# A change to a kernel

A Trainium2 kernel in raw Bass. Each change is traced through the code before it is run; then its result is given, and at the end why.

## The inputs

From the reference program:

~~~python
D_MODEL = 1024
BATCH = 1
SEQ = 1024
DEPTH = 2
CHUNK = 64
N_EVEN = (DEPTH + 1) // 2
N_ODD = DEPTH // 2
RMS_EPS = 1e-6
L2_EPS = 1e-6
F32 = jnp.float32
BRANCH_WIDTH = D_MODEL // 2
MIX_WIDTH = 2 * BRANCH_WIDTH
GDN_HEAD_DIM = 128
GDN_HEADS = BRANCH_WIDTH // GDN_HEAD_DIM
GDN_CONV = 4
SWA_HEAD_DIM = 64
SWA_Q_HEADS = BRANCH_WIDTH // SWA_HEAD_DIM
SWA_KV_HEADS = SWA_Q_HEADS // 4
SWA_KV_WIDTH = SWA_KV_HEADS * SWA_HEAD_DIM
SWA_WINDOW = 128
SWA_WINDOW_CHUNKS = SWA_WINDOW // CHUNK
REL_BUCKETS = 32
REL_MAX_DIST = SWA_WINDOW
S5_GROUP = 16
S5_GROUPS = BRANCH_WIDTH // S5_GROUP
S5_STATE = 64
RWKV_HEAD_DIM = 64
RWKV_HEADS = BRANCH_WIDTH // RWKV_HEAD_DIM
RWKV_DECAY_LORA = 64
RWKV_A_LORA = 64
RWKV_GN_EPS = 64e-5
RWKV_SHIFT_WIDTH = 3 * BRANCH_WIDTH + RWKV_DECAY_LORA + RWKV_A_LORA
EVEN_SIZES = (3 * BRANCH_WIDTH, GDN_HEADS, GDN_HEADS, BRANCH_WIDTH, BRANCH_WIDTH, SWA_KV_WIDTH, SWA_KV_WIDTH, BRANCH_WIDTH)
EVEN_COLS = sum(EVEN_SIZES)
~~~

The reference program's inputs, by name, type and shape:

~~~text
x: float32 [1, 1024, 1024]
even_norm: float32 [1, 1024]
even_w_in: float32 [1, 1024, 3336]
gdn_conv_w: float32 [1, 4, 1536]
gdn_a_log: float32 [1, 4]
gdn_dt_bias: float32 [1, 4]
gdn_out_norm: float32 [1, 128]
swa_q_norm: float32 [1, 64]
swa_k_norm: float32 [1, 64]
swa_sinks: float32 [1, 8]
even_w_out: float32 [1, 1024, 1024]
rel_bias: float32 [32, 8]
odd_norm: float32 [1, 1024]
odd_w_in: float32 [1, 1024, 3200]
s5_lambda_re: float32 [1, 32, 64]
s5_lambda_im: float32 [1, 32, 64]
s5_log_step: float32 [1, 32]
s5_b_re: float32 [1, 32, 64, 16]
s5_b_im: float32 [1, 32, 64, 16]
s5_c_re: float32 [1, 32, 16, 64]
s5_c_im: float32 [1, 32, 16, 64]
s5_d: float32 [1, 512]
s5_w_glu: float32 [1, 512, 1024]
rwkv_mu: float32 [1, 1664]
rwkv_w0: float32 [1, 512]
rwkv_w2: float32 [1, 64, 512]
rwkv_a0: float32 [1, 512]
rwkv_a2: float32 [1, 64, 512]
rwkv_k_k: float32 [1, 512]
rwkv_k_a: float32 [1, 512]
rwkv_r_k: float32 [1, 8, 64]
rwkv_ln_w: float32 [1, 512]
rwkv_ln_b: float32 [1, 512]
odd_w_out: float32 [1, 1024, 1024]
~~~

## The kernel

This version passes the check below. Parts that the changes do not touch are left out, as marked.

~~~python
from contextlib import ExitStack
import math
import numpy as np
import concourse.bass as bass
from concourse import mybir
F32 = mybir.dt.float32
F32R = mybir.dt.float32r
I32 = mybir.dt.int32
ALU = mybir.AluOpType
ACT = mybir.ActivationFunctionType
AX = mybir.AxisListType.X
D, T, P = 1024, 1024, 128
KT = D // P
NT = T // P
W = D // 2
WB = W // P
# ... lines 17 to 30 left out
C_PARAM = C_SUM2 + 63
# ... lines 32 to 54 left out
    for at, n, scale, eps in ((0, 8, 1, 64 * RMS_EPS), (8, 2, 1 / 64, RMS_EPS), (10, 4, 128, 128 * L2_EPS), (14, 4, 1, L2_EPS)):
# ... lines 56 to 62 left out
class Core:
    def __init__(self, nc, ctx):
        self.nc, self.ctx = nc, ctx
        self.taken = []
        self.output_stored = [nc.alloc_semaphore(name=f"output_stored{i}") for i in range(3)]
        ctx.enter_context(nc.allow_non_contiguous_dma(reason="per-channel vectors"))
        self.base = -(-nc.sbuf_base // 64) * 64
        self.areas = [(lo, hi, nc.alloc_sbuf_tensor_at(name, [P, hi - lo], F32, offset=self.base + 4 * lo))
                      for name, lo, hi in AREAS]
        self.ps = ctx.enter_context(nc.psum_tensor("banks", [P, 8, 512], F32))
    def sem(self, name, kept=False):
        handle = self.nc.alloc_semaphore(name=name)
        if not kept:
            self.taken.append(handle)
        return handle
    def old_sems(self):
        old, self.taken = self.taken, []
        return old
    def clear(self, pool, old):
        for handle in old:
            pool.sem_clear(handle)
    def release(self, old):
        for handle in old:
            self.nc.release_semaphore(handle)
# ... lines 87 to 92 left out
    def at(self, col, shape, rows=(0, P)):
        n = int(np.prod(shape))
        (lo, area), = [(lo, area) for lo, hi, area in self.areas if lo <= col and col + n <= hi]
        v = area[rows[0]:rows[1], col - lo:col - lo + n]
        if len(shape) == 1:
            return v
        names = "abcd"[:len(shape)]
        return v.rearrange(f"p ({' '.join(names)}) -> p {' '.join(names)}", **{x: s for x, s in zip(names[1:], shape[1:])})
A_CST = 0
# ... lines 102 to 104 left out
A_BIG = 4224
A_F = [20608 + 4096 * i for i in range(7)]
A_T = 49280
# ... lines 108 to 112 left out
        self.eng, self.sem, self.n = eng, sem, 0
# ... lines 114 to 120 left out
def three_passes(nc, out, w, x, start, stop):
    nc.tensor.matmul(out, w[0], x[1], start=start, stop=False)
    nc.tensor.matmul(out, w[1], x[0], start=False, stop=False)
    return nc.tensor.matmul(out, w[0], x[0], start=False, stop=stop)
def norm_transpose(co, tag, src, gain, ahead, first=False):
# ... lines 126 to 132 left out
    ident = co.at(A_CST + C_ID, (P,))
    loaded = [co.sem(f"{tag}_loaded{i}") for i in range(4)]
# ... lines 135 to 140 left out
        def _(sp):
            for i in range(NT):
                if i >= 4:
                    sp.wait_ge(turned, 2 * (i - 3))
                sp.dma_start(ring[i % 4], src[i * P:(i + 1) * P, :]).then_inc(loaded[i % 4], 16)
                if i == 0:
                    sp.dma_start(gn, gain.rearrange("(k p) -> p k", p=P)).then_inc(gained, 16)
            for to, what, sem in ahead:
                sp.dma_start(to, what).then_inc(sem, 16)
# ... lines 150 to 203 left out
        def _(pool):
            for n in range(0, 2 * NT, 2):
                pool.wait_ge(high, n + 1)
                nc.gpsimd.tensor_tensor(part(xl, n), tmp[n % 4], part(xh, n).bitcast(F32), ALU.subtract).then_inc(low_even, 1)
# ... lines 208 to 223 left out
def project_ahead(co, tag, w, blocks, small=None):
    co.weights_in = [co.sem(f"{tag}_w{i}") for i in range(3)]
    co.small_in = co.sem(f"{tag}_small_in")
    loads = [(weight_slot(co, n), w[:, blocks[n][0]:blocks[n][0] + P].rearrange("(k p) n -> p k n", p=P), co.weights_in[n]) for n in range(3)]
# ... lines 228 to 237 left out
def side_by_side(co, *programs):
# ... lines 239 to 241 left out
        def _(sp):
            in_turn(sp, *of("sync"))
        @block.tensor
        def _(pe):
            in_turn(pe, *of("tensor"))
        @block.gpsimd
        def _(pool):
            in_turn(pool, *of("gpsimd"))
        @block.scalar
        def _(act):
            in_turn(act, *of("scalar"))
        @block.vector
        def _(dve):
            in_turn(dve, *of("vector"))
# ... lines 256 to 264 left out
def project(co, tag, w, blocks, conv_w=None, small=None, mu=None, also=None, beside=None, glu=None):
    nc = co.nc
    xh, xl = co.xt
    NW = 3
    wr = [weight_slot(co, i) for i in range(NW)]
    wh, wl = co.w_parts
# ... lines 271 to 277 left out
    loaded, small_in = co.weights_in, co.small_in
    narrow = co.at(A_F[4] + 3072, (T,), (0, 8))
    spilled, gate_in = ([co.sem(f"{tag}_{x}{i}") for i in range(2)] for x in ("spilled", "gate_in"))
    cw_in, cw_half, high, low, small_high, small_low, multiplied, evacuated, convolved, tanhed, finished, small_done, small_taken, small_turned, small_out, pads, dch = (
# ... lines 282 to 285 left out
    for n, (_, kind, _) in enumerate(blocks):
# ... lines 287 to 298 left out
    co.u_spilled = spilled
    with nc.Block() as block:
# ... lines 301 to 322 left out
        def _(pe):
# ... lines 324 to 331 left out
            for n in range(NB):
# ... lines 333 to 342 left out
                if n in glu_no:
                    if glu_no[n] == 0:
                        pe.wait_ge(glu["low"], WB)
                    for k in range(WB):
                        for part in range(2):
                            for h in range(2):
                                hs, kw = slice(h * 512, (h + 1) * 512), WB * part + k
                                last = three_passes(nc, co.ps[:, 4 * part + 2 * (n % 2) + h, :], (wh[n % 2][:, kw, :], wl[n % 2][:, kw, :]),
                                                    (glu["x"][0][k][:, hs], glu["x"][1][k][:, hs]), k == 0, k == WB - 1)
                else:
                    for h in range(2):
                        hs = slice(h * 512, (h + 1) * 512)
# ... lines 355 to 360 left out
        def _(pool):
            aside = Beside(beside, "gpsimd", pool)
            for r in raw:
                nc.gpsimd.memset(r[:, 0:4], 0.0).then_inc(pads, 1)
            if small is not None:
                pool.wait_ge(small_high, 1)
                nc.gpsimd.tensor_tensor(sl.rearrange("p k n -> p (k n)"), wsmall, sh.rearrange("p k n -> p (k n)").bitcast(F32), ALU.subtract).then_inc(small_low, 1)
            for n in range(NB):
                pool.wait_ge(high, n + 1)
                nc.gpsimd.tensor_tensor(wl[n % 2], wr[n % NW], wh[n % 2].bitcast(F32), ALU.subtract).then_inc(low, 1)
                aside.upto(n)
        @block.scalar
        def _(act):
# ... lines 374 to 400 left out
            for n, (col, kind, dst) in enumerate(blocks):
# ... lines 402 to 407 left out
                else:
                    free_slot(n)
                    act.wait_ge(multiplied, n + 1)
                    if kind in ("turned", "turned_gate"):
                        to, mine = by_chunk(out), mine.rearrange("p h (c j) -> p (h c) j", j=SC8)
                    else:
                        to = out.rearrange("p (h t) -> p h t", h=2)
# ... lines 415 to 484 left out
def norm_blocks(co, tag, items, params, fetch=(), ahead=(), beside=None):
    nc = co.nc
    R, Q = 32, T // 4
    sq = [co.at(A_T + 1024 * i, (T,)) for i in range(3)]
    rows = co.at(A_T + 2048, (Q,))
    high, low = co.row_parts
    scale, eps = (co.at(A_CST + C_PARAM + 2 * params + i, (1,)) for i in range(2))
# ... lines 492 to 496 left out
    paired, squared, summed, rooted, inverted, high_r, low_r, spread, normed, gated, fetched = (co.sem(f"{tag}_{x}") for x in (
        "paired", "squared", "summed", "rooted", "inverted", "high_r", "low_r", "spread", "normed", "gated", "fetched"))
    hs = [slice(512 * h, 512 * h + 512) for h in range(2)]
# ... lines 500 to 503 left out
            def _(sp):
                for dst, src, sem in ahead:
                    sp.dma_start(dst, src).then_inc(sem, 16)
                for dst, src in fetch:
                    sp.dma_start(dst, src).then_inc(fetched, 16)
                if fetch:
                    sp.wait_ge(fetched, 16 * len(fetch))
        @block.scalar
        def _(act):
            for n, item in enumerate(items):
                if n >= 3:
                    act.wait_ge(summed, n - 2)
                nc.scalar.activation(sq[n % 3], item[0], ACT.Square).then_inc(squared, 1)
            act.wait_ge(summed, N)
            nc.scalar.activation(rows, co.ps[:, 0, 0:Q], ACT.Sqrt, bias=eps, scale=scale).then_inc(rooted, 1)
            act.wait_ge(inverted, 1)
            for q, (_, of) in enumerate(quarters):
                nc.scalar.activation(high[:, of], rows, ACT.Copy, scale=own_quarter[:, q:q + 1]).then_inc(high_r, 1)
            if beside:
                beside["scalar"](act)
        @block.gpsimd
        def _(pool):
            for n in gates:
                pool.wait_ge(squared, n + 1)
                nc.gpsimd.tensor_tensor(items[n][0], items[n][0], items[n][3], ALU.mult).then_inc(gated, 1)
            if beside:
                beside["gpsimd"](pool)
# ... lines 531 to 572 left out
def invert(co, tag, store, at, narrow=False, pace=lambda t: t):
# ... lines 574 to 588 left out
    def gpsimd(pool):
        yield pace(0)
        nc.gpsimd.memset(v, 0.0).then_inc(cleared, 1)
        pool.wait_ge(cleared, 1)
        nc.gpsimd.memset(strided(v, 0, (B + 1, B)), 1.0).then_inc(cleared, 1)
        yield pace(34)
        pool.wait_ge(x_ready, 1)
        nc.gpsimd.memset(x11[0:32, :, 32:64], 0.0).then_inc(zeroed, 1)
# ... lines 597 to 725 left out
    return dict(gpsimd=gpsimd, vector=vector, scalar=scalar, tensor=tensor)
def gdn_gates(co, a_log, dt_bias):
# ... lines 728 to 736 left out
    loaded, on_act, on_dve, on_pe, dch = (co.sem(f"gate_{x}") for x in ("loaded", "on_act", "on_dve", "on_pe", "dch"))
    with nc.Block() as block:
        @block.sync
        def _(sp):
            sp.dma_start(dtb, dt_bias.rearrange("(o h) -> o h", o=1).to_broadcast([P, HG])).then_inc(loaded, 16)
            sp.dma_start(alog, a_log.rearrange("(o h) -> o h", o=1).to_broadcast([P, HG])).then_inc(loaded, 16)
# ... lines 743 to 776 left out
        def _(pe):
            pe.wait_ge(on_dve, 3)
            nc.tensor.matmul(co.ps[:, 0, 0:N], co.at(A_CST + C_UT0, (P,)), g, start=True, stop=True).then_inc(on_pe, 1)
            nc.tensor.matmul(co.ps[:, 1, 0:N], co.at(A_CST + C_ONE, (P,)), g, start=True, stop=True).then_inc(on_pe, 1)
def gdn_chunks(co):
# ... lines 782 to 786 left out
    ident = co.at(A_CST + C_ID, (P,))
# ... lines 788 to 793 left out
    cumulated, products, clipped, decayed, grown, masked, qkd, n_made, q_scaled, turned, k_out, v_out, sliced, dch = (
# ... lines 795 to 874 left out
        def _(pool):
            for c in range(NT):
                ct = slice(c * P, (c + 1) * P)
                pool.wait_ge(decayed, c + 1)
                if c:
                    pool.wait_ge(n_made, c)
                nc.gpsimd.tensor_tensor(di, dt2(co), incl, ALU.mult).then_inc(masked, 1)
                nc.gpsimd.tensor_tensor(ds, dt2(co), strict, ALU.mult).then_inc(masked, 1)
                pool.wait_ge(grown, c + 1)
                pool.wait_ge(products, c + 1)
                nc.gpsimd.tensor_tensor(q[:, :, ct], q[:, :, ct], eg, ALU.mult).then_inc(q_scaled, 1)
# ... lines 886 to 900 left out
        def _(pool):
            nc.gpsimd.memset(S, 0.0).then_inc(zeroed, 1)
# ... lines 903 to 955 left out
        def _(act):
            for c in range(NT):
                for pair in range(2):
                    n = 2 * c + pair
                    act.wait_ge(vn_made, n + 1)
                    if c:
                        act.wait_ge(outs, n - 1)
                    nc.scalar.activation(VN[:, 2 * pair:2 * pair + 2, :], bank(1, pair), ACT.Copy).then_inc(vn_out, 1)
                for pair in range(2):
                    act.wait_ge(outs, 2 * c + pair + 1)
                    nc.scalar.activation(o[:, 2 * pair:2 * pair + 2, c * P:(c + 1) * P], bank(2, pair), ACT.Copy).then_inc(o_out, 1)
def bias_beside(co, rel_bias, early):
# ... lines 968 to 971 left out
    co.skew = nc.dram_tensor("bias_by_query", (heads, 64 * 192), F32, kind="Internal").ap()
    tabled, hotted, tabulated, skewed = (co.sem(f"bias_{x}") for x in ("tabled", "hotted", "tabulated", "skewed"))
    def sync(sp):
        yield 3
        sp.dma_start(rb, rel_bias).then_inc(tabled, 16)
        loads = early(sp)
# ... lines 978 to 989 left out
    def tensor(pe):
        yield 3
        pe.wait_ge(tabled, 16)
        nc.tensor.matmul(co.ps[0:heads, 7, 0:192], rb, co.at(A_CST + C_HOT, (192,), (0, 32)), start=True, stop=True).then_inc(hotted, 1)
    def vector(dve):
        yield 4
        dve.wait_ge(hotted, 1)
        nc.vector.tensor_copy(table, co.ps[0:heads, 7, 0:192]).then_inc(tabulated, 1)
    return dict(sync=sync, tensor=tensor, vector=vector)
def swa_prepare(co, sinks):
    nc = co.nc
    kd, vw, bias, bias0 = swa_views(co)
# ... lines 1002 to 1005 left out
    with nc.Block() as block:
        @block.sync
        def _(sp):
            for h in range(2):
                sp.dma_start(kd[64 * h:64 * h + 64, 1 - h, 64:], kb[64 - 64 * h:128 - 64 * h, :]).then_inc(moved, 16)
            for h in range(2):
                slid = co.skew.rearrange("(b h) z -> h b z", h=2)[h][:, 63:63 + 64 * 191].rearrange("b (q x) -> q b x", x=191)
                sp.dma_start(bias[64 * h:64 * h + 64, :, :], slid[:, :, 0:P]).then_inc(biased, 16)
            sp.wait_ge(moved, 16 * 4)
        @block.gpsimd
        def _(pool):
            nc.gpsimd.memset(vbp[:, 0:64], 0.0).then_inc(padded, 1)
            nc.gpsimd.memset(kd[:, :, 0:64], 0.0).then_inc(padded, 1)
        @block.tensor
        def _(pe):
            pe.wait_ge(padded, 1)
            for n in range(NC):
                last = nc.tensor.transpose(co.ps[:, 2 + n // 4, (n % 4) * P:(n % 4 + 1) * P], vbp[:, 64 * n:64 * n + P], co.at(A_CST + C_ID, (P,)))
            last.then_inc(turned, 1)
        @block.scalar
        def _(act):
            for h in range(2):
                act.dma_start(sink[64 * h:64 * h + 64, :], sinks.rearrange("(o b h) -> h o b", o=1, h=2)[h].to_broadcast([64, WB])).then_inc(moved, 16)
            act.wait_ge(turned, 1)
            nc.scalar.activation(vw.rearrange("p (b n) d -> p b (n d)", b=4), co.ps[:, 2:6, :], ACT.Copy).then_inc(vout, 1)
        @block.vector
        def _(dve):
            for h in range(2):
                nc.vector.tensor_copy(kd[64 * h:64 * h + 64, h, 64:], kb[64 * h:64 * h + 64, :]).then_inc(out1, 1)
            nc.vector.memset(bias0[:, :, 0:64], NEG).then_inc(out1, 1)
            dve.wait_ge(biased, 32)
            nc.vector.tensor_copy(bias0[:, :, 64:P], bias[:, :, 64:P]).then_inc(out1, 1)
def swa_views(co):
    kd = co.at(A_BIG + 8192, (2, T + 64))
    vw = co.at(A_BIG + 8192 + 2176, (16, P))
    bias = co.at(A_BIG + 8192 + 2176 + 2048, (WB, P))
    bias0 = co.at(A_BIG + 8192 + 2176 + 2048 + 512, (WB, P))
    return kd, vw, bias, bias0
def swa_attend(co, zb):
    nc = co.nc
    kd, vw, bias, bias0 = swa_views(co)
    qb = co.at(A_F[3], (WB, T))
    sink = co.at(A_MISC + 564, (WB,))
    ident = co.at(A_CST + C_ID, (P,))
# ... lines 1050 to 1054 left out
    scored, maxed, inverted, shifted, powered, normed, turned, pt_out, mixed, gated, dch = (
        co.sem(f"swa_{x}") for x in ("scored", "maxed", "inverted", "shifted", "powered", "normed", "turned", "pt_out", "mixed", "gated", "dch"))
# ... lines 1057 to 1059 left out
    with nc.Block() as block:
        @block.tensor
        def _(pe):
# ... lines 1063 to 1075 left out
            for n in range(steps):
# ... lines 1077 to 1085 left out
                if n >= 2:
                    pe.wait_ge(gated, n - 1)
# ... lines 1088 to 1095 left out
                last.then_inc(mixed, 1)
        @block.vector
        def _(dve):
            link = Chain(dve, dch)
            def gate(n):
                dve.wait_ge(mixed, n + 1)
                z = zb[:, :, C * 64 * n:C * 64 * (n + 1)].rearrange("p b (c t) -> p b c t", c=C)
                nc.vector.tensor_tensor(z, z, co.ps[:, 6 + n % 2, :].rearrange("p (c b t) -> p b c t", b=WB, c=C), ALU.mult).then_inc(gated, 1)
            def first(n):
# ... lines 1105 to 1116 left out
                nc.vector.tensor_tensor(of_chunks(es[i]), sink_c, of_chunks(mx[i]), ALU.subtract).then_inc(maxed, 1)
# ... lines 1118 to 1130 left out
        def _(pool):
            def shift(n):
                pool.wait_ge(maxed, n + 1)
                nc.gpsimd.tensor_tensor(sc[n % 3], sc[n % 3], bc(mx[n % 3], P), ALU.subtract).then_inc(shifted, 1)
            shift(0)
            for n in range(steps):
                if n + 1 < steps:
                    shift(n + 1)
                pool.wait_ge(inverted, n + 1)
                nc.gpsimd.tensor_tensor(sc[n % 3], sc[n % 3], bc(sm[n % 3], P), ALU.mult).then_inc(normed, 1)
        @block.scalar
        def _(act):
            def power(n):
                act.wait_ge(shifted, n + 1)
                nc.scalar.activation(es[n % 3], es[n % 3], ACT.Exp).then_inc(powered, 1)
                nc.scalar.activation(sc[n % 3], sc[n % 3], ACT.Exp).then_inc(powered, 1)
            power(0)
            for n in range(steps):
                if n + 1 < steps:
                    power(n + 1)
                if n >= 2:
                    act.wait_ge(mixed, n - 1)
# ... lines 1153 to 1226 stand in the diff
    co.xt = [co.rounded(f"xt_{n}", A_BIG + 8192 * i, (KT, T)) for i, n in enumerate(("hi", "lo"))]
    co.w_parts = [[co.rounded(f"w_{n}{i}", A_F[5] + 3072 + 2048 * m + 1024 * i, (KT, P)) for i in range(2)] for m, n in enumerate(("hi", "lo"))]
    co.small_parts = [co.rounded(f"wsmall_{n}", A_MISC + 704 + 64 * i, (KT, 8)) for i, n in enumerate(("hi", "lo"))]
    co.row_parts = [co.rounded(f"rows_{n}", A_T + 1024 * i, (T,)) for i, n in enumerate(("hi", "lo"))]
    co.hot_r = co.rounded("one_hot", A_MISC + 832, (32,))
    co.pairs_r = co.rounded("pairs", A_T + 3072, (5, P))
    co.eps_at = {RMS_EPS: A_MISC + 568, GN_EPS: A_MISC + 569, 128 * L2_EPS: A_MISC + 570, 64 * RMS_EPS: A_MISC + 571}
    with nc.Block() as block:
        @block.sync
        def _(sp):
            sp.dma_start(co.at(A_CST, (C_ALL,)), cst).then_inc(co.constants_in, 16)
        @block.gpsimd
        def _(pool):
            for eps, col in co.eps_at.items():
                nc.gpsimd.memset(co.at(col, (1,)), eps).then_inc(set_, 1)
def even_layer(co, a, x, dst):
    nc = co.nc
    q, k, v, qb = ([co.at(A_F[i] + T * b, (T,)) for b in range(WB)] for i in range(4))
    za, zb = ([co.at(A_F[i] + T * b, (T,)) for b in range(WB)] for i in (5, 6))
# ... lines 1246 to 1249 left out
    zg = nc.dram_tensor("even_gates", (2 * WB, P, T), F32, kind="Internal").ap()
# ... lines 1251 to 1253 left out
    blocks += [(EVEN["zb"] + P * b, "gate", zg[WB + b]) for b in range(WB)]
    small = (EVEN["beta"], 2 * HG, co.at(A_MISC + 192, (NT, 2 * HG)))
    qn, kn, on = (co.at(A_MISC + 560 + i, (1,)) for i in range(3))
# ... lines 1257 to 1261 left out
    norm_transpose(co, "en", x, a["even_norm"][0], project_ahead(co, "ep", a["even_w_in"][0], blocks, small) + gains, first=True)
    project(co, "ep", a["even_w_in"][0], blocks, conv_w=a["gdn_conv_w"][0], small=small, also=(gains_in, 16 * len(gains)), beside=bias_beside(co, a["rel_bias"], s5_early(co, a)))
    norm_blocks(co, "eq", [(x_, 64, qn, None) for x_ in qb] + [(kb, 64, kn, None)] + [(x_, 128, 1.0, None) for x_ in q + k], 0,
                fetch=[(zb[b], zg[WB + b]) for b in range(WB)] + [(za[b], zg[b]) for b in range(WB)])
    swa_prepare(co, a["swa_sinks"][0])
    swa_attend(co, co.at(A_F[6], (WB, T)))
    gdn_gates(co, a["gdn_a_log"][0], a["gdn_dt_bias"][0])
    gdn_chunks(co)
    side_by_side(co, invert(co, "gi", store_slot(co, 0), GDN_INVERT))
    gdn_state(co)
# ... lines 1272 to 1279 stand in the diff
TP1 = 6.28125
TP2 = float(np.float32(np.floor((TWO_PI - TP1) * 2 ** 21) / 2 ** 21))
TP3 = TWO_PI - TP1 - TP2
MAGIC = 12582912.0
def complex_product(nc, link, out, x, y, t):
    tt = nc.vector.tensor_tensor
    tt(t[0], x[0], y[0], ALU.mult)
    link(tt(t[1], x[1], y[1], ALU.mult))
    link(tt(out[0], t[0], t[1], ALU.subtract))
# ... lines 1289 to 1302 left out
        self.before = [[whole[:, 0:2, :], whole[:, 2:4, :]], half]
# ... lines 1304 to 1320 left out
def s5_early(co, a):
    s = co.s5 = S5(co)
    co.s5_loaded, co.b_in, co.d_in = (co.sem(f"s5_{x}", kept=True) for x in ("loaded", "b_in", "d_in"))
    def sync(sp):
        yield 4
        sp.dma_start(s.lam_re, a["s5_lambda_re"][0].rearrange("(a g) p -> g p a", g=2)).then_inc(co.s5_loaded, 16)
        yield 6
        sp.dma_start(s.lam_im, a["s5_lambda_im"][0].rearrange("(a g) p -> g p a", g=2)).then_inc(co.s5_loaded, 16)
        for i, name in enumerate(("re", "im")):
            yield 14 + 2 * i
            sp.dma_start(s.braw[i], a[f"s5_b_{name}"][0].rearrange("(a g) p c -> (g p) a c", g=2)).then_inc(co.b_in, 16)
        yield 18
        for g in range(2):
            sp.dma_start(s.log_step[64 * g:64 * g + 64, :], a["s5_log_step"][0].rearrange("(o a g) -> g o a", o=1, g=2)[g].to_broadcast([64, NPAIR])).then_inc(co.s5_loaded, 16)
        sp.dma_start(s.dcol, a["s5_d"][0].rearrange("(b p) -> p b", p=P)).then_inc(co.d_in, 16)
    return sync
def s5_ahead(co, a):
    co.c_in = co.sem("s5_c_in")
    return [(co.s5.cnat[i][:, :, d, :], a[f"s5_c_{name}"][0].rearrange("g c p -> (g c) p").rearrange("(n q) p -> q n p", q=P), co.c_in)
            for i, name in enumerate(("re", "im")) for d in range(2)]
def s5_beside(co, a, u5, y5, ahead):
# ... lines 1342 to 1344 left out
    (dt, ar, ai, mag, mag8, sn, cs, lbre, lbim, den, fre, fim, k_, r_, t1, t2, u0, u1, n0, n1) = (s.small(i) for i in range(20))
    lre, lim, ls = s.lam_re, s.lam_im, s.log_step
    ident = co.at(A_CST + C_ID, (P,))
# ... lines 1348 to 1354 left out
    def sync(sp):
# ... lines 1356 to 1377 left out
        for dst, src in ahead:
            sp.dma_start(dst, src).then_inc(ahead_in, 16)
        yield 29
        sp.wait_ge(ahead_in, 16 * len(ahead))
    def gpsimd(pool):
        yield 4
        pool.wait_ge(ck_made, 1)
        for t in s.toep:
            nc.gpsimd.memset(t, 0.0).then_inc(zeroed, 1)
    def scalar(act):
# ... lines 1388 to 1392 left out
        nc.scalar.activation(mag8, ar, ACT.Exp, scale=8.0).then_inc(grown, 1)
# ... lines 1394 to 1396 left out
        def take_bp(i):
            for n in range(4):
                act.wait_ge(bp_turned, 4 * i + n + 1)
                nc.scalar.activation(s.bpt[n][i], co.ps[:, 4 + n, :].rearrange("p (a t) -> p a t", a=4), ACT.Copy).then_inc(bp_taken, 1)
        def place(b):
# ... lines 1402 to 1405 left out
            for g in range(2):
                nc.scalar.activation(kst[:, :, g, :], co.ps[0:SCH, 4 + g, :].rearrange("p (m t) -> p m t", m=4), ACT.Copy).then_inc(k_out, 1)
# ... lines 1408 to 1536 left out
    def vector(dve):
# ... lines 1538 to 1599 left out
        for at, powers in ((4, (1, 2, 4)), (5, (8, 16)), (6, (32,)), (7, (64,))):
# ... lines 1601 to 1653 left out
        def low_of(b):
            dve.wait_ge(high, b + 1)
            tt(s.y_low[b], s.y[b], s.y_high[b].bitcast(F32), ALU.subtract).then_inc(low, 1)
# ... lines 1657 to 1679 left out
    return dict(sync=sync, gpsimd=gpsimd, scalar=scalar, tensor=tensor, vector=vector), dict(x=(s.y_high, s.y_low), low=low)
LOGW = -math.exp(-0.5)
class R7:
    def __init__(self, co, half):
# ... lines 1684 to 1686 left out
        at = A_F[5] if half else A_F[0]
        self.kk, self.b = co.at(at, (2, T)), co.at(at + 2048, (2, T))
        self.zd = co.at(A_F[6] + 2048 * half, (2, T))
        self.bon = co.at(A_BIG + 13568 if half else A_F[4] + 1024, (2, T))
        self.wa = co.at(A_F[4], (T,))
        self.cols = {n: co.at(m + 600 + 4 * i, (WB,)) for i, n in enumerate(("w0", "a0", "k_k", "k_a", "omka", "r_k", "ln_w", "ln_b"))}
        self.scale = co.at(m + 640 + 16 * half, (2, NT))
        self.lw, self.g, self.centred, self.late = ([co.at(A_BIG + 4096 + 2048 * i + 1024 * j, (T,)) for j in range(2)] for i in range(4))
        self.w2a2 = co.at(A_EARLY, (W,))
        self.rk1 = [co.at(A_BIG + 15872 + P * i, (P,)) for i in range(2)]
        self.n_st = co.at(A_BIG + 4096 * half, (NT * 4, P))
        self.blocks = co.at(R7_INVERT[half]["blocks"], (NT * 4, 32))
        self.ring = [co.at(A_BIG + 9216 + 1536 * i, (4, 3, P)) for i in range(2)]
def r7_ahead(co, a):
    x = R7(co, 0)
    col = lambda ap: ap.rearrange("(b p) -> p b", p=P)
    return [(x.cols[n], src) for n, src in (
# ... lines 1704 to 1713 stand in the diff
    nc = co.nc
    half, Q = x.half, T // 4
    c_ = lambda n, j: x.cols[n][:, x.b0 + j:x.b0 + j + 1]
    (started, halved, made, tanhed, rated, mixed, kk_raw, squared, summed, rooted, inverted, high_r, low_r, spread, normed, paired, scanned, centred, shifted,
     e0_out, e2_out, e1_out, formed, bonus, bout, b_rated, used, zeroed, pairs_made, kept, sliced, dch) = (co.sem(f"r7p{half}_{y}") for y in (
         "started", "halved", "made", "tanhed", "rated", "mixed", "kk_raw", "squared", "summed", "rooted", "inverted", "high_r", "low_r", "spread", "normed",
         "paired", "scanned", "centred", "shifted", "e0_out", "e2_out", "e1_out", "formed", "bonus", "bout", "b_rated", "used", "zeroed", "pairs_made",
         "kept", "sliced", "dch"))
# ... lines 1722 to 1725 left out
    sq = [co.at(A_T + 1024 * j, (T,)) for j in range(2)]
# ... lines 1727 to 1729 left out
    scale, eps = (co.at(A_CST + C_PARAM + 4 + i, (1,)) for i in range(2))
    own_quarter = co.at(A_CST + C_QUARTER, (4,))
    quarters = [(slice(32 * q, 32 * q + 32), slice(Q * q, Q * q + Q)) for q in range(4)]
    strict = co.at(A_CST + C_M4 + P, (P,)).bitcast(I32)
    def tensor(pe):
# ... lines 1735 to 1762 left out
        for j in range(2):
            if j:
                pe.wait_ge(bout, 1)
            for h in range(2):
                hs = slice(512 * h, 512 * h + 512)
# ... lines 1768 to 1770 left out
        for c in range(NT):
# ... lines 1772 to 1777 left out
            if c >= 3:
                pe.wait_ge(kept, c - 2)
# ... lines 1780 to 1783 left out
    def scalar(act):
# ... lines 1785 to 1787 left out
        for j in range(2):
            yield 1 + 7 * j
            for part, (out, bias) in enumerate(((x.lw[j], "w0"), (x.b[:, j, :], "a0"))):
                act.wait_ge(made, 2 * j + part + 1)
                nc.scalar.activation(out, wide(2 * j + part), ACT.Tanh, bias=c_(bias, j), scale=0.5).then_inc(tanhed, 1)
            act.wait_ge(tanhed, 2 * j + 1)
            nc.scalar.activation(x.lw[j], x.lw[j], ACT.Copy, bias=LOGW / 2, scale=LOGW / 2).then_inc(rated, 1)
            act.wait_ge(tanhed, 2 * j + 2)
            nc.scalar.activation(x.b[:, j, :], x.b[:, j, :], ACT.Copy, bias=0.5, scale=0.5).then_inc(mixed, 1)
            act.wait_ge(mixed, 2 * j + 1)
            nc.scalar.activation(x.late[j], x.b[:, j, :], ACT.Identity, bias=c_("omka", j), scale=c_("k_a", j)).then_inc(mixed, 1)
            nc.scalar.activation(x.kk[:, j, :], x.k[:, j, :], ACT.Copy, scale=c_("k_k", j)).then_inc(kk_raw, 1)
            nc.scalar.activation(sq[j], x.k[:, j, :], ACT.Square, scale=c_("k_k", j)).then_inc(squared, 1)
        yield 9
        act.wait_ge(summed, 2)
        nc.scalar.activation(rows, banks(1)[:, 0, 0:Q], ACT.Sqrt, bias=eps, scale=scale).then_inc(rooted, 1)
        for j in range(2):
            if j:
                yield d + 13
                act.wait_ge(inverted, 1)
                for q, (_, of) in enumerate(quarters):
                    nc.scalar.activation(high[:, of], rows, ACT.Copy, scale=own_quarter[:, q:q + 1]).then_inc(high_r, 1)
# ... lines 1810 to 1815 left out
            nc.scalar.activation(x.centred[j], x.centred[j], ACT.Exp, scale=-1.0).then_inc(e1_out, 1)
            nc.scalar.activation(x.late[j], x.late[j], ACT.Exp).then_inc(e2_out, 1)
        for c0, c1 in ((0, 3), (3, 6), (6, 8)):
            yield d + 31 + c1
            act.wait_ge(kept, c1)
            for b in range(4):
                own = slice(32 * b, 32 * b + 32)
                nc.scalar.activation(x.blocks[own, 4 * c0:4 * c1, :], x.n_st[own, 4 * c0:4 * c1, 32 * b:32 * b + 32], ACT.Copy).then_inc(sliced, 1)
    def gpsimd(pool):
# ... lines 1825 to 1827 left out
        for j in range(2):
# ... lines 1829 to 1831 left out
            nc.gpsimd.tensor_tensor(x.late[j], x.centred[j], x.lw[j], ALU.subtract).then_inc(shifted, 1)
        for j in range(2):
            yield d + 17 + 2 * j
            pool.wait_ge(normed, j + 1)
            nc.gpsimd.tensor_tensor(x.b[:, j, :], x.b[:, j, :], x.kk[:, j, :], ALU.mult).then_inc(b_rated, 1)
# ... lines 1837 to 1888 left out
        for q, (_, of) in enumerate(quarters):
# ... lines 1890 to 1915 left out
    return dict(tensor=tensor, scalar=scalar, gpsimd=gpsimd, vector=vector)
def r7_state(co, x):
# ... lines 1918 to 1920 left out
    ident = co.at(A_CST + C_ID, (P,))
    tok = [[co.at(A_T + 384 * (2 * j + i), (3, P)) for i in range(2)] for j in range(2)]
    S, R, SA = (co.at(A_T + 1536 + 256 * i, (2, P)) for i in range(3))
    zeroed, turned, tok_out, pairs_made, kept, rs, r_out, solved, sa_out, ys, y_out, grown, added, updated = (
        co.sem(f"r7s{half}_{y}") for y in ("zeroed", "turned", "tok_out", "pairs_made", "kept", "rs", "r_out", "solved", "sa_out", "ys", "y_out", "grown", "added", "updated"))
# ... lines 1926 to 1929 left out
    def gpsimd(pool):
        yield -1
        nc.gpsimd.memset(S, 0.0).then_inc(zeroed, 1)
    def tensor(pe):
# ... lines 1934 to 1939 left out
        def pairs(c, j):
            ct = slice(c * P, (c + 1) * P)
            for a, rows in enumerate(halves):
                h = 2 * j + a
                if c or j:
                    pe.wait_ge(kept, 4 * c + h - 1)
# ... lines 1946 to 1954 left out
        for c in range(NT):
# ... lines 1956 to 1959 left out
            pe.wait_ge(kept, 4 * c + 4)
# ... lines 1961 to 1998 left out
    def vector(dve):
        def keep(c, j):
            if c >= 2:
                dve.wait_ge(ys, c - 1)
            for h in (2 * j, 2 * j + 1):
                dve.wait_ge(pairs_made, 4 * c + h + 1)
                nc.vector.copy_predicated(x.ring[c % 2][:, h, :, :], mask, scores(h).rearrange("p (s t) -> p s t", s=3)).then_inc(kept, 1)
# ... lines 2006 to 2008 left out
        for c in range(NT):
# ... lines 2010 to 2019 left out
            for d in halves:
                nc.vector.tensor_tensor(S[d, :, d], S[d, :, d], solve[d, :, d], ALU.add).then_inc(added, 1)
            for h, d in enumerate(halves):
                dve.wait_ge(added, 2 * c + h + 1)
                nc.vector.tensor_tensor(S[d, :, d], S[d, :, d], bc(x.scale[d, :, c], 64), ALU.mult).then_inc(updated, 1)
# ... lines 2025 to 2027 left out
    def scalar(act):
        def take(c, j):
# ... lines 2030 to 2032 left out
            nc.scalar.activation(tok[j][c % 2], turns.rearrange("p (i t) -> p i t", i=3), ACT.Copy).then_inc(tok_out, 1)
# ... lines 2034 to 2036 left out
        for c in range(NT):
# ... lines 2038 to 2044 left out
            nc.scalar.activation(SA, solve, ACT.Copy, scale=-1.0).then_inc(sa_out, 1)
            yield 10 * c + 8
            act.wait_ge(ys, c + 1)
            nc.scalar.activation(x.kk[:, :, c * P:(c + 1) * P], out, ACT.Copy).then_inc(y_out, 1)
# ... lines 2049 to 2051 left out
    return dict(gpsimd=gpsimd, tensor=tensor, vector=vector, scalar=scalar)
def gates_of(co, gates):
    gates_in = co.sem("r7_gates_in")
    def sync(sp):
        yield 0
        for half in range(2):
            x = R7(co, half)
            for j in range(2):
                sp.dma_start(x.zd[:, j, :], gates[WB + x.b0 + j]).then_inc(gates_in, 16)
# ... lines 2061 to 2125 stand in the diff
    nc = co.nc
    u5 = nc.dram_tensor("u_by_chunk", (W, SC8, P), F32, kind="Internal").ap()
    y5 = nc.dram_tensor("y_by_chunk", (W, SC8, P), F32, kind="Internal").ap()
    zg = nc.dram_tensor("odd_gates", (2 * WB, P, T), F32, kind="Internal").ap()
    oc = nc.dram_tensor("s5_out", (WB, P, T), F32, kind="Internal").ap()
    r, k, v, zc = ([co.at(A_F[i] + T * b, (T,)) for b in range(WB)] for i in (1, 2, 3, 0))
    at = lambda name, b: ODD[name] + P * b
    blocks = [(at("u", b), "turned", u5[b * P:(b + 1) * P, :, :].rearrange("p j c -> p (j c)")) for b in range(WB)]
    blocks += [(at("zc", b), "turned_gate", zg[b]) for b in range(WB)] + [(at("zd", b), "gate", zg[WB + b]) for b in range(WB)]
    blocks += [(at("r", b), "shift", r[b]) for b in range(WB)] + [(ODD["wa"], "shift", co.at(A_F[4], (T,)))]
    blocks += [(at("k", b), "shift", k[b]) for b in range(WB)] + [(at("v", b), "shift", v[b]) for b in range(3)]
    blocks += [(P * b, "glu", oc[b]) for b in range(WB)] + [(at("v", 3), "shift", v[3])]
    norm_transpose(co, "on", x, a["odd_norm"][0], project_ahead(co, "op", a["odd_w_in"][0], blocks) + s5_ahead(co, a))
    s5, gelu = s5_beside(co, a, u5, y5, r7_ahead(co, a))
    project(co, "op", a["odd_w_in"][0], blocks, mu=a["rwkv_mu"][0], beside=s5,
            glu=dict(w=a["s5_w_glu"][0], gate=zg, x=gelu["x"], low=gelu["low"]))
    first, second = R7(co, 0), R7(co, 1)
# ... lines 2143 to 2155 stand in the diff
          "rwkv_a2", "rwkv_k_k", "rwkv_k_a", "rwkv_r_k", "rwkv_ln_w", "rwkv_ln_b", "odd_w_out"]
def build(nc, a, cst, out):
    with ExitStack() as ctx:
        co = Core(nc, ctx)
        h = nc.dram_tensor("h_between_layers", (T, D), F32, kind="Internal").ap()
        start(co, cst)
        even_layer(co, a, a["x"][0], h)
        odd_layer(co, a, h, out[0])
def kernel(**inputs):
# ... lines 2165 to 2171 left out
    out = nc.dram_tensor("out", (1, T, D), F32, kind="ExternalOutput").ap()
# ... lines 2173 to 2175 left out
~~~

## The check

Each version is built for the chip and then run in the instruction-level simulator with its race detector on. The run must end, and the outputs must be finite and agree with the reference within bounds. A version can fail by a data race, a semaphore race, a deadlock, NaN or inf, wrong values, a read of memory that it has not written, or a refusal by the build. The simulator fills memory that was never written with NaN and refuses most reads of bytes that still belong to an earlier tile. The race detector takes semaphore waits and drains, with what follows from them, as order. Queue order serves between TensorE's matmuls and transposes, except in the row-tile case below; on another engine it does not order a compute instruction's write after an earlier compute instruction's read, whatever the distance. It also counts as data races, when nothing orders them, two engines on one PSUM bank and 32-partition quadrant, reads included; two matmuls from different row tiles of one tiling mode into one bank and quadrant; and two Pool instructions in which different Q7 cores both read or both write the same 16 partitions, the cores being counted from each operand's start partition. A wait on an engine's compute instruction covers its earlier compute instructions. Most reads of SBUF or PSUM bytes last written under another tensor's name are refused, padding included.

## Change 1, to the kernel above

~~~diff
--- before.py
+++ after.py
@@ -1153,74 +1153,88 @@
                 for c in range(C):
                     act.wait_ge(turned, C * n + c + 1)
                     nc.scalar.activation(pt[n % 2][:, WB * c:WB * c + WB, :], banks(4)[:, WB * c:WB * c + WB, :], ACT.Copy).then_inc(pt_out, 1)
-def project_out(co, tag, w, mixed, hi_at, lo_at, res, dst, stored, ahead=None):
+def project_out(co, tag, w, mixed, hi_at, lo_at, res, dst, stored, fetched=False, fetch=(), early=KT, ready=None):
     nc = co.nc
     mh, ml = ([co.rounded(f"{tag}_{n}{k}", at[k], (T,)) for k in range(KT)] for n, at in (("mh", hi_at), ("ml", lo_at)))
     wh, wl = co.xt
     wr = [co.at(A_F[4] + 1024 * i, (D,)) for i in range(3)]
     rr = [co.at(A_T + 1024 * i, (D,)) for i in range(3)]
-    old = co.old_sems()
-    loaded = ahead or [co.sem(f"{tag}_w{i}") for i in range(3)]
+    loaded = fetched or [co.sem(f"{tag}_w{i}") for i in range(3)]
     resin = [co.sem(f"{tag}_r{i}") for i in range(3)]
-    high_w, high_m, low_w, low_m, multiplied, added = (co.sem(f"{tag}_{x}") for x in ("high_w", "high_m", "low_w", "low_m", "multiplied", "added"))
-    with nc.Block() as block:
-        @block.sync
-        def _(sp):
+    mixed_in, high_w, high_m, low_w, low_m, multiplied, added = (
+        co.sem(f"{tag}_{x}") for x in ("mixed_in", "high_w", "high_m", "low_w", "low_m", "multiplied", "added"))
+    base = 20 if early < KT else 0
+    def sync(sp):
+        yield 0
+        for k in range(3):
+            if not fetched:
+                sp.dma_start(wr[k], w[k * P:(k + 1) * P, :]).then_inc(loaded[k], 16)
+            if k < len(fetch):
+                sp.dma_start(*fetch[k]).then_inc(mixed_in, 16)
+        for to, what in fetch[3:]:
+            sp.dma_start(to, what).then_inc(mixed_in, 16)
+        for k in range(3):
+            sp.dma_start(rr[k], res[k * P:(k + 1) * P, :]).then_inc(resin[k], 16)
+        for k in range(3, KT):
+            sp.wait_ge(low_w, k - 2)
+            sp.dma_start(wr[k % 3], w[k * P:(k + 1) * P, :]).then_inc(loaded[k % 3], 16)
+        for t in range(NT):
+            sp.wait_ge(added, t + 1)
+            sp.dma_start(dst[t * P:(t + 1) * P, :], rr[t % 3]).then_inc(stored[t % 3], 16)
+            if t + 3 < NT:
+                sp.wait_ge(stored[t % 3], 16 * (t // 3 + 1))
+                sp.dma_start(rr[t % 3], res[(t + 3) * P:(t + 4) * P, :]).then_inc(resin[t % 3], 16)
+        for i in range(3):
+            sp.wait_ge(stored[i], 16 * len(range(i, NT, 3)))
+    def scalar(act):
+        for k in range(KT):
+            yield 5 + 2.5 * k if k < early else base + k
+            if k < len(fetch):
+                act.wait_ge(mixed_in, 16 * (k + 1))
+            if k == early:
+                act.wait_ge(*ready)
+            nc.scalar.activation(mh[k], mixed[k], ACT.Copy).then_inc(high_m, 1)
+            act.wait_ge(loaded[k % 3], 16 * (k // 3 + 1))
+            nc.scalar.activation(wh[:, k, :], wr[k % 3], ACT.Copy).then_inc(high_w, 1)
+    def gpsimd(pool):
+        for k in range(KT):
+            yield 5 + 2.5 * k if k < early else base + k
+            pool.wait_ge(high_m, k + 1)
+            nc.gpsimd.tensor_tensor(ml[k], mixed[k], mh[k].bitcast(F32), ALU.subtract).then_inc(low_m, 1)
+    def tensor(pe):
+        def products(t, k):
+            ts_ = slice(t * P, (t + 1) * P)
+            for h in range(2):
+                hs = slice(h * 512, (h + 1) * 512)
+                last = three_passes(nc, co.ps[:, 2 * (t % 4) + h, :], (mh[k][:, ts_], ml[k][:, ts_]), (wh[:, k, hs], wl[:, k, hs]), k == 0, k == KT - 1)
+            if k == KT - 1:
+                last.then_inc(multiplied, 1)
+        for k in range(KT):
+            yield 8 + 3.5 * k if k < early else base + 2 + k
+            if k == early:
+                pe.wait_ge(*ready)
+                for k_ in range(early):
+                    products(3, k_)
+            pe.wait_ge(low_m, k + 1)
+            pe.wait_ge(low_w, k + 1)
+            for t in range(3 if k < early < KT else 4):
+                products(t, k)
+        yield base + 40
+        for t in range(4, NT):
+            pe.wait_ge(added, t - 3)
             for k in range(KT):
-                if k >= 3:
-                    sp.wait_ge(low_w, k - 2)
-                if k >= 3 or ahead is None:
-                    sp.dma_start(wr[k % 3], w[k * P:(k + 1) * P, :]).then_inc(loaded[k % 3], 16)
-                if k < 3:
-                    sp.dma_start(rr[k], res[k * P:(k + 1) * P, :]).then_inc(resin[k], 16)
-            for t in range(NT):
-                sp.wait_ge(added, t + 1)
-                sp.dma_start(dst[t * P:(t + 1) * P, :], rr[t % 3]).then_inc(stored[t % 3], 16)
-                if t + 3 < NT:
-                    sp.wait_ge(stored[t % 3], 16 * (t // 3 + 1))
-                    sp.dma_start(rr[t % 3], res[(t + 3) * P:(t + 4) * P, :]).then_inc(resin[t % 3], 16)
-            for i in range(3):
-                sp.wait_ge(stored[i], 16 * len(range(i, NT, 3)))
-        @block.scalar
-        def _(act):
-            for k in range(KT):
-                nc.scalar.activation(mh[k], mixed[k], ACT.Copy).then_inc(high_m, 1)
-                act.wait_ge(loaded[k % 3], 16 * (k // 3 + 1))
-                nc.scalar.activation(wh[:, k, :], wr[k % 3], ACT.Copy).then_inc(high_w, 1)
-        @block.gpsimd
-        def _(pool):
-            for k in range(KT):
-                pool.wait_ge(high_m, k + 1)
-                nc.gpsimd.tensor_tensor(ml[k], mixed[k], mh[k].bitcast(F32), ALU.subtract).then_inc(low_m, 1)
-            co.clear(pool, old)
-        @block.tensor
-        def _(pe):
-            def products(t, k):
-                ts_ = slice(t * P, (t + 1) * P)
-                for h in range(2):
-                    hs = slice(h * 512, (h + 1) * 512)
-                    last = three_passes(nc, co.ps[:, 2 * (t % 4) + h, :], (mh[k][:, ts_], ml[k][:, ts_]), (wh[:, k, hs], wl[:, k, hs]), k == 0, k == KT - 1)
-                if k == KT - 1:
-                    last.then_inc(multiplied, 1)
-            for k in range(KT):
-                pe.wait_ge(low_m, k + 1)
-                pe.wait_ge(low_w, k + 1)
-                for t in range(4):
-                    products(t, k)
-            for t in range(4, NT):
-                pe.wait_ge(added, t - 3)
-                for k in range(KT):
-                    products(t, k)
-        @block.vector
-        def _(dve):
-            for k in range(KT):
-                dve.wait_ge(high_w, k + 1)
-                nc.vector.tensor_tensor(wl[:, k, :], wr[k % 3], wh[:, k, :].bitcast(F32), ALU.subtract).then_inc(low_w, 1)
-            for t in range(NT):
-                dve.wait_ge(multiplied, t + 1)
-                dve.wait_ge(resin[t % 3], 16 * (t // 3 + 1))
-                nc.vector.tensor_tensor(rr[t % 3], rr[t % 3], co.ps[:, 2 * (t % 4):2 * (t % 4) + 2, :].rearrange("p b n -> p (b n)"), ALU.add).then_inc(added, 1)
-    co.release(old)
+                products(t, k)
+    def vector(dve):
+        for k in range(KT):
+            yield (6, 9.5, 11, 15.5)[k] if k < early < KT else base + k
+            dve.wait_ge(high_w, k + 1)
+            nc.vector.tensor_tensor(wl[:, k, :], wr[k % 3], wh[:, k, :].bitcast(F32), ALU.subtract).then_inc(low_w, 1)
+        yield base + 40
+        for t in range(NT):
+            dve.wait_ge(multiplied, t + 1)
+            dve.wait_ge(resin[t % 3], 16 * (t // 3 + 1))
+            nc.vector.tensor_tensor(rr[t % 3], rr[t % 3], co.ps[:, 2 * (t % 4):2 * (t % 4) + 2, :].rearrange("p b n -> p (b n)"), ALU.add).then_inc(added, 1)
+    return dict(sync=sync, scalar=scalar, gpsimd=gpsimd, tensor=tensor, vector=vector)
 def start(co, cst):
     nc = co.nc
     co.constants_in, set_ = co.sem("constants"), co.sem("epsilons")
@@ -1272,8 +1286,9 @@
     w_in = [co.sem(f"eout_w{k}", kept=True) for k in range(3)]
     norm_blocks(co, "eo", [(x_, 128, on, za_) for x_, za_ in zip(v, za)], 1,
                 ahead=[(co.at(A_F[4] + 1024 * k, (D,)), a["even_w_out"][0][k * P:(k + 1) * P, :], sem) for k, sem in enumerate(w_in)])
-    project_out(co, "eout", a["even_w_out"][0], v + zb,
-                [A_F[0] + 1024 * k for k in range(KT)], [A_F[2] + 1024 * k for k in range(KT)], x, dst, [co.sem(f"eout_stored{i}", kept=True) for i in range(3)], ahead=w_in)
+    out_stored = [co.sem(f"eout_stored{i}", kept=True) for i in range(3)]
+    side_by_side(co, clearing(co, at=100), project_out(co, "eout", a["even_w_out"][0], v + zb, [A_F[0] + 1024 * k for k in range(KT)], [A_F[2] + 1024 * k for k in range(KT)],
+                                                       x, dst, out_stored, fetched=w_in))
 SG, SP, SCH, SC8 = 32, 64, 16, 8
 NPAIR = SG // 2
 TWO_PI = 2 * math.pi
@@ -1704,10 +1719,10 @@
         ("w0", col(a["rwkv_w0"][0])), ("a0", col(a["rwkv_a0"][0])), ("k_k", col(a["rwkv_k_k"][0])), ("k_a", col(a["rwkv_k_a"][0])),
         ("r_k", a["rwkv_r_k"][0].rearrange("(b h) d -> (h d) b", h=2)), ("ln_w", col(a["rwkv_ln_w"][0])), ("ln_b", col(a["rwkv_ln_b"][0])))] + [
         (x.w2a2[0:64, :], a["rwkv_w2"][0]), (x.w2a2[64:128, :], a["rwkv_a2"][0])]
-def clearing(co):
+def clearing(co, at=-2):
     old = co.old_sems()
     def gpsimd(pool):
-        yield -2
+        yield at
         co.clear(pool, old)
     return dict(gpsimd=gpsimd, old=old)
 def r7_prepare(co, x, d):
@@ -2061,65 +2076,56 @@
         sp.wait_ge(gates_in, 16 * 4)
     co.gates_in = gates_in
     return dict(sync=sync)
-def out_ahead(co, loads, ahead):
-    zc_in = co.sem("zc_in")
-    def sync(sp):
-        yield 0
-        for dst, src, sem in ahead:
-            sp.dma_start(dst, src).then_inc(sem, 16)
-        for dst, src in loads:
-            sp.dma_start(dst, src).then_inc(zc_in, 16)
-        sp.wait_ge(zc_in, 16 * len(loads))
-    return dict(sync=sync)
-def r7_finish(co, x, gated=None):
+def r7_finish(co, x, gated, at, first_bank, pace):
     nc = co.nc
     half = x.half
     y = x.kk.rearrange("p j (g v) -> p (j g) v", v=64)
-    sq = co.at(A_BIG, (32, 64))
-    yt = [co.at(A_BIG + 2048 + 1024 * j, (T,)) for j in range(2)]
+    sq = co.at(at, (32, 64))
+    yt = [co.at(at + 2048 + 1024 * j, (T,)) for j in range(2)]
     mean, var, rs = (co.at(A_MISC + 680 + 32 * i, (32,)) for i in range(3))
     ident = co.at(A_CST + C_ID, (P,))
     summed, rooted, normed, turned, mapped, done, dch = (co.sem(f"r7n{half}_{y_}") for y_ in ("summed", "rooted", "normed", "turned", "mapped", "done", "dch"))
     c_ = lambda n, j: x.cols[n][:, x.b0 + j:x.b0 + j + 1]
+    co.finish_done = done
     def vector(dve):
         link = Chain(dve, dch)
-        yield 5
+        yield pace(0)
         link(nc.vector.tensor_reduce(mean, y, AX, ALU.add))
         link(nc.vector.tensor_scalar(mean, mean, 1.0 / 64, None, ALU.mult))
-        yield 8
+        yield pace(2)
         link(nc.vector.tensor_tensor(y, y, bc(mean, 64), ALU.subtract))
-        yield 15
+        yield pace(4)
         link(nc.vector.tensor_tensor(sq, y, y, ALU.mult))
-        yield 18
+        yield pace(5.5)
         nc.vector.tensor_reduce(var, sq, AX, ALU.add).then_inc(summed, 1)
-        yield 25
+        yield pace(8)
         dve.wait_ge(rooted, 1)
         link(nc.vector.reciprocal(rs, rs))
         nc.vector.tensor_tensor(y, y, bc(rs, 64), ALU.mult).then_inc(normed, 1)
         for j in range(2):
-            yield 45 + 20 * j
+            yield pace(13 + 4 * j)
             dve.wait_ge(mapped, j + 1)
             link(nc.vector.tensor_tensor(yt[j], yt[j], x.bon[:, j, :], ALU.add))
-            yield 48 + 20 * j
+            yield pace(14 + 4 * j)
             if gated is not None:
                 dve.wait_ge(*gated)
             nc.vector.tensor_tensor(x.r[:, j, :], x.zd[:, j, :], yt[j], ALU.mult).then_inc(done, 1)
     def scalar(act):
-        yield 20
+        yield pace(7)
         act.wait_ge(summed, 1)
         nc.scalar.activation(rs, var, ACT.Sqrt, bias=co.at(co.eps_at[GN_EPS], (1,)), scale=1.0 / 64).then_inc(rooted, 1)
         for j in range(2):
-            yield 40 + 20 * j
+            yield pace(12.4 + 4 * j)
             act.wait_ge(turned, j + 1)
-            nc.scalar.activation(yt[j], co.ps[:, 0:2, :].rearrange("p h t -> p (h t)"), ACT.Identity, bias=c_("ln_b", j), scale=c_("ln_w", j)).then_inc(mapped, 1)
+            nc.scalar.activation(yt[j], co.ps[:, first_bank:first_bank + 2, :].rearrange("p h t -> p (h t)"), ACT.Identity, bias=c_("ln_b", j), scale=c_("ln_w", j)).then_inc(mapped, 1)
     def tensor(pe):
         for j in range(2):
-            yield 35 + 20 * j
+            yield pace(10 + 5 * j)
             pe.wait_ge(normed, 1)
             if j:
                 pe.wait_ge(mapped, 1)
             for c in range(NT):
-                last = nc.tensor.transpose(co.ps[:, c // 4, (c % 4) * P:(c % 4 + 1) * P], x.kk[:, j, c * P:(c + 1) * P], ident)
+                last = nc.tensor.transpose(co.ps[:, first_bank + c // 4, (c % 4) * P:(c % 4 + 1) * P], x.kk[:, j, c * P:(c + 1) * P], ident)
             last.then_inc(turned, 1)
     return dict(vector=vector, scalar=scalar, tensor=tensor)
 def odd_layer(co, a, x, dst):
@@ -2143,13 +2149,10 @@
     side_by_side(co, clearing(co), r7_prepare(co, first, 0))
     side_by_side(co, clearing(co), invert(co, "ri0", first.n_st, R7_INVERT[0], narrow=True), r7_prepare(co, second, 33))
     side_by_side(co, clearing(co), r7_state(co, first), invert(co, "ri1", second.n_st, R7_INVERT[1], narrow=True, pace=lambda t: 1.5 * t))
-    side_by_side(co, clearing(co), gates_of(co, zg), r7_state(co, second), r7_finish(co, first, gated=(co.gates_in, 64)))
-    w_out = a["odd_w_out"][0]
-    w_in = [co.sem(f"oout_w{i}", kept=True) for i in range(3)]
-    ahead = [(co.at(A_F[4] + 1024 * i, (D,)), w_out[i * P:(i + 1) * P, :], sem) for i, sem in enumerate(w_in)]
-    side_by_side(co, clearing(co), r7_finish(co, second), out_ahead(co, [(zc[b], oc[b]) for b in range(WB)], ahead))
-    project_out(co, "oout", w_out, zc + r,
-                [A_F[2] + 1024 * k for k in range(KT)], [A_F[0] + 1024 * k for k in range(KT)], x, dst, co.output_stored, ahead=w_in)
+    side_by_side(co, clearing(co), gates_of(co, zg), r7_state(co, second), r7_finish(co, first, (co.gates_in, 64), A_BIG, 0, lambda t: 5 + 3.4 * t))
+    side_by_side(co, clearing(co, at=100), r7_finish(co, second, None, A_BIG + 4096, 6, lambda t: t),
+                 project_out(co, "oout", a["odd_w_out"][0], zc + r, [A_F[2] + 1024 * k for k in range(KT)], [A_F[0] + 1024 * k for k in range(KT)], x, dst,
+                             co.output_stored, fetch=[(zc[b], oc[b]) for b in range(WB)], early=WB, ready=(co.finish_done, 2)))
 INPUTS = ["x", "even_norm", "even_w_in", "gdn_conv_w", "gdn_a_log", "gdn_dt_bias", "gdn_out_norm", "swa_q_norm", "swa_k_norm",
           "swa_sinks", "even_w_out", "rel_bias", "odd_norm", "odd_w_in", "s5_lambda_re", "s5_lambda_im", "s5_log_step",
           "s5_b_re", "s5_b_im", "s5_c_re", "s5_c_im", "s5_d", "s5_w_glu", "rwkv_mu", "rwkv_w0", "rwkv_w2", "rwkv_a0",
~~~

### Trace

**1. Hunks in order.**
- `project_out` becomes generators. It gains semaphore `mixed_in`, arguments `fetched`, `fetch`, `early`, `ready`, and `base` (20 or 0). Buffers are `mh`, `ml`, `wh`, `wl`, `wr` (A_F[4]), `rr` (A_T), with all 8 banks.
- The even call goes through `side_by_side` with `clearing(co, at=100)` and `fetched=w_in`.
- `clearing` takes `at`.
- `out_ahead` is removed, and with it `sp.wait_ge(zc_in, 16 * len(loads))` and a block boundary.
- `r7_finish` takes `at`, `first_bank`, `pace`, and publishes `co.finish_done`.
- In the odd layer, the second finish and the output projection share one block. `zc` loads through `fetch`, with `early=4`.

**2. Even call.** `early=KT=8`, so `base=0`, `k == early` never holds, and `ready=None` is never unpacked. `fetch=()` issues nothing. PE runs t=0..3 for every k on banks 0..7, then t=4..7 behind `added` >= t-3 (1..4), as in the removed code. `loaded[k % 3]` needs 16, 16, 16, 32, 32, 32, 48, 48. `w_in` gives the first 16 of each, and sync adds the others behind `low_w` k-2. The waits match the old ones.

**3. Which `finish_done`?** Arguments evaluate left to right: `clearing`, then `r7_finish(co, second, ...)`, then `project_out(... ready=(co.finish_done, 2))`. The semaphore is the second half's `done`, which is raised exactly twice.

**4. SBUF overlap, odd block.** The second finish has sq at A_BIG+4096..6144, yt at 6144..8192 and bon at 13568..15616.
- `wh[:, k]` is A_BIG+1024k, so k=0..3 ends at 4096, clear of sq. Slices k=4..7 cover sq and yt, but act executes `act.wait_ge(*ready)` at k=4 first. `done` 2 follows every DVE use of them.
- `wl[:, k]` is A_BIG+8192+1024k. Early ones end at 12288, below bon. k=5..7 touch bon, but DVE waits `high_w` >= k+1, raised by act after `ready`.
- kk at A_F[5] and zd at A_F[6]+2048 are apart from wr, mh and ml. `rr` at A_T is not used by this finish.

**5. PSUM.** The finish transposes into banks 6 and 7. Early products use t=0..2, banks 0..5. At k=4, PE waits `done` 2, runs `products(3, 0..3)` into banks 6, 7, then continues k=4..7 with all four t. Tile t=3 therefore gets each k once, start first. Act's read of banks 6, 7 precedes `mapped`, which precedes `done`. No collision of engines is left on these banks.

**6. Can the interleaving lock?** Taking the yields as the order:
- Act: project 5; finish 7; project 7.5, 10; finish 12.4; project 12.5; finish 16.4; project 24.
- DVE: finish to 5.5; project 6; finish 8; project 9.5, 11; finish 13, 14; project 15.5; finish 17, 18; project 24.
- PE: project 8; finish 10; project 11.5; finish 15; project 15, 18.5.

DVE at 8 needs `rooted` from act 7, which needs `summed` from 5.5. PE 10 needs `normed` from 8. Act 12.4 needs PE 10. DVE 15.5 needs act 12.5, whose `loaded[0]` >= 32 needs sync's k=3 load after `low_w` 1 from DVE 6. DVE 17 needs act 16.4, which needs PE 15. Act 24 needs `done` from 18. No cycle appears. The body of `in_turn` is left out.

**7. First finish with new pace.** Times 5+3.4t give DVE 23.7 -> act 28.8 -> DVE 32.2 -> PE 39 -> act 47.2 -> DVE 49.2 -> PE 56 -> act 60.8 -> DVE 62.8. Producers precede consumers. A_BIG and banks 0, 1 are the former values.

**8. Clears at 100.** The list is taken before this block's semaphores are created, so it holds the preceding blocks' unkept ones. `w_in` and `out_stored` are kept. A current wait would have to name one of the cleared handles, and none printed does.

**9. Who orders the `zc` loads before their readers?** Sync at yield 0 runs k=0, 1, 2:
- `sp.dma_start(wr[k], ...)` on `loaded[k]`, then `sp.dma_start(*fetch[k]).then_inc(mixed_in, 16)`.
- `for to, what in fetch[3:]` issues the fourth, also on `mixed_in`.

There is no wait among the four. Each writes one `zc[b]` (A_F[0]+1024b), and all raise the same `mixed_in`. Act does:
- k=0: `act.wait_ge(mixed_in, 16)`, then `activation(mh[0], mixed[0])`, a read of `zc[0]`.
- k=1: 32, reads `zc[1]`. k=2: 48. k=3: 64.

Could another increment meet the wait for 16? All four transfers can be in flight before any completes. The sequencer only issues them. The Trainium skill's page "DMA: Bandwidth & Descriptors" states that completion is not FIFO per issuing engine, and that a wait on a semaphore shared by DMAs in flight can pass before the earlier one has landed, because the later one's engine completions fill the count. It asks for one semaphore per in-flight slot. So `mixed_in` >= 16 may be met by `zc[1]`'s increments, or a mixture, while `zc[0]` is not complete. The same holds at 32 and 48. Only 64 at k=3 names all four.

**10. Does any other line close it?** `loaded[0]` >= 16 is waited after the read of `mixed[0]` and belongs to another DMA. `yield 5` only places code on the queue. In the old code sync waited `zc_in` >= 64, the full total, and the block ended before `project_out` read. Both protections are gone. The other multi-DMA waits printed in full, `fetched`, `moved`, `biased`, `ahead_in` and `gates_in`, use full totals, and ring loads have separate semaphores, so nothing printed shows a partial wait being accepted.

**11. Neighbours.** `resin` and `stored` are one per slot, with reuse behind `stored[t % 3]`. Pool's `ml[k]` in place over `mixed[k]` waits `high_m`, after act's read. Those are sound.

**12. Weighing.** Spaces, banks, names and turn order hold. The fault is `mixed_in`: waits at 16, 32 and 48 that different unordered DMA increments can meet. It exists on the structure of the code, whatever the timing. The forecast is a semaphore race at act's first wait. The same gap also leaves the read of `zc[0]` unordered with its DMA, so a data-race report is the alternative. A pass would need the checker to take same-queue completions as ordered.

Verdict before the run: it fails with a semaphore race (chance of passing: 13 in 100).

### Result

The version failed with a semaphore race.

~~~text
SemaphoreRace: Activation (I-12148) waits for semaphore $184 oout_mixed_in >= 16, which can be met by SP (I-11631) (incremented it to 16) and also by SP (I-11636) (incremented it to 64): on hardware the wait may pass after either.
~~~

## Trying a fix

Step 9 found this. In the message, Activation's wait for `oout_mixed_in` >= 16 can be met by SP I-11631's increment or by I-11636's, which brings it to 64. Each `zc[b]` load needs its own semaphore, which keeps the loads in flight together.

~~~diff
--- before.py
+++ after.py
@@ -1162,6 +1162,7 @@
     loaded = fetched or [co.sem(f"{tag}_w{i}") for i in range(3)]
     resin = [co.sem(f"{tag}_r{i}") for i in range(3)]
-    mixed_in, high_w, high_m, low_w, low_m, multiplied, added = (
-        co.sem(f"{tag}_{x}") for x in ("mixed_in", "high_w", "high_m", "low_w", "low_m", "multiplied", "added"))
+    mixed_in = [co.sem(f"{tag}_mixed_in{i}") for i in range(len(fetch))]
+    high_w, high_m, low_w, low_m, multiplied, added = (
+        co.sem(f"{tag}_{x}") for x in ("high_w", "high_m", "low_w", "low_m", "multiplied", "added"))
     base = 20 if early < KT else 0
     def sync(sp):
@@ -1171,7 +1172,7 @@
                 sp.dma_start(wr[k], w[k * P:(k + 1) * P, :]).then_inc(loaded[k], 16)
             if k < len(fetch):
-                sp.dma_start(*fetch[k]).then_inc(mixed_in, 16)
-        for to, what in fetch[3:]:
-            sp.dma_start(to, what).then_inc(mixed_in, 16)
+                sp.dma_start(*fetch[k]).then_inc(mixed_in[k], 16)
+        for (to, what), sem in zip(fetch[3:], mixed_in[3:]):
+            sp.dma_start(to, what).then_inc(sem, 16)
         for k in range(3):
             sp.dma_start(rr[k], res[k * P:(k + 1) * P, :]).then_inc(resin[k], 16)
@@ -1191,5 +1192,5 @@
             yield 5 + 2.5 * k if k < early else base + k
             if k < len(fetch):
-                act.wait_ge(mixed_in, 16 * (k + 1))
+                act.wait_ge(mixed_in[k], 16)
             if k == early:
                 act.wait_ge(*ready)
~~~

Each of the four semaphores gets one DMA's 16 increments, and Activation waits for all 16 before it reads that `zc[b]`, so no other transfer can meet the wait. The odd call takes three more semaphores and the even call one fewer. The remaining risks are the semaphore total, which left-out lines decide in part, and a second fault behind the first; steps 4 to 8 hold, so a pass is likely. Chance of passing: 87 in 100.

The patched version passed the check.

The run confirms that the race is gone and that the semaphore total fits; it bears out the forecast, though the patched version was not run on a chip. The patch cures the fault: each wait takes one transfer's full count. All four loads stay in flight together and the staged start of the projection is kept. It costs three more semaphores in the odd call, and no other printed place shows the same slip.

## Why change 1 failed

The deciding rule is in the Trainium skill's "DMA: Bandwidth & Descriptors": completion is not FIFO per issuing engine, and DMAs in flight on one semaphore can fill each other's count. Before the change, `sp.wait_ge(zc_in, 16 * len(loads))` and the block's end protected the reads.

A chip could be harmed too: `activation(mh[0], mixed[0], ACT.Copy)` could read `zc[0]` before all of it has landed. The skill page records stale partitions on trn2 from this pattern; this kernel's case on a chip was not run.

The trace in hindsight. The forecast was right, and by the real cause; steps 9 and 10 decided it, and they hold. Step 6 rested partly on the left-out body of `in_turn`. The result settles the doubt in step 12: the increments of these four DMAs, issued from one queue on one semaphore with no wait among them, are not taken as ordered. The patched version supports steps 2 to 8, since it passed with the bank split, the turns, the `ready` waits and the late clears kept.

To carry over. When a change replaces one wait for the full total of several DMAs with staged waits as each is consumed, check that each staged wait takes the full total of the DMAs that can raise its semaphore by then. Give each stage its own semaphore, or issue a later stage's DMA on the shared one only after the earlier stage's wait or increments. Loads consumed at the same stage may share one semaphore. A partial total over DMAs that are in flight together names no particular transfer, even when all are issued from one queue.
